# A change to a kernel

A Trainium2 kernel in raw Bass. Each change is traced through the code before it is run; then its result is given, and at the end why.

## The inputs

From the reference program:

~~~python
D_MODEL = 1024
BATCH = 1
SEQ = 256
DEPTH = 2
N_META = 16
GRID_W = 64
Q_BLOCK = 128
HEAD_DIM = 64
A_HEADS = D_MODEL // 256
A_VDIM = 2 * HEAD_DIM
B_HEADS = D_MODEL // 128
B_KV_HEADS = 2
C_HEADS = D_MODEL // 64
C_KV_HEADS = 2
WINDOW = 128
D_FF = 4 * D_MODEL
REL_BUCKETS = 32
REL_MAX_DIST = 128
REL_HEADS = A_HEADS + C_HEADS
ROPE_THETA = 10000.0
ROPE_AXIS_DIM = HEAD_DIM // 2
EPS = 1e-6
NEG_INF = -1e30
N_EVEN = (DEPTH + 1) // 2
N_ODD = DEPTH // 2
A_Q = A_HEADS * 2 * HEAD_DIM
A_K = A_HEADS * 2 * HEAD_DIM
A_V = A_HEADS * A_VDIM
B_Q = B_HEADS * HEAD_DIM
B_K = B_KV_HEADS * HEAD_DIM
B_V = B_KV_HEADS * HEAD_DIM
EVEN_SPLITS = (A_Q, A_Q + A_K, A_Q + A_K + A_V, A_Q + A_K + A_V + B_Q, A_Q + A_K + A_V + B_Q + B_K)
EVEN_IN = A_Q + A_K + A_V + B_Q + B_K + B_V
EVEN_MIX = A_HEADS * A_VDIM + B_HEADS * HEAD_DIM
C_Q = C_HEADS * HEAD_DIM
C_K = C_KV_HEADS * HEAD_DIM
ODD_SPLITS = (C_Q, C_Q + C_K)
ODD_IN = C_Q + 2 * C_K
ODD_MIX = C_HEADS * HEAD_DIM
def setup_inputs(seed=0):
    out = dict(first_inputs(seed))
    for name, value in second_inputs(seed + 1).items():
        if name != "x":
            out[name + "_2"] = value
    return out
def setup_inputs(seed=0):
    import zlib
    import numpy as np
    out = dict(_drawn_inputs(seed))
    spreads = {}
    factors = {'qk_norm': 2.93,
     'sinks': 8.0,
     'kv_norm_2': 4.58,
     'attn_norm_2': 8.0,
     'router_group_b_2': 6.098,
     'router_expert_b_2': 8.0}
    for name, (base, spread) in spreads.items():
        noise = np.random.default_rng([zlib.crc32(name.encode()), seed]).standard_normal(out[name].shape)
        drawn = base * np.exp(spread * noise) if base else spread * noise
        out[name] = __import__('jax').numpy.asarray(drawn.astype(out[name].dtype))
    for name, factor in factors.items():
        out[name] = (out[name] * factor).astype(out[name].dtype)
    return out
~~~

## The kernel

This version passes the check below. Parts that the changes do not touch are left out, as marked.

~~~python
import math
from contextlib import ExitStack
import numpy as np
import concourse.bass as bass
from concourse import mybir
F32 = mybir.dt.float32
F32R = mybir.dt.float32r
I32 = mybir.dt.int32
BF16 = mybir.dt.bfloat16
ALU = mybir.AluOpType
ACT = mybir.ActivationFunctionType
AX = mybir.AxisListType
P = 128
D = 1024
KC = D // P
META, REAL = 16, 256
T0 = META + REAL
# ... lines 18 to 23 left out
A_HEADS, C_HEADS = 4, 16
BUCKETS = 32
NREL = 2 * T0 - 1
TW = 416
RET_H = 4
EXPERTS = 16
HALF = 64
OVER = 8
PAIRS = (EXPERTS + OVER) // 2
FFB = 8
NEG = -1e30
# ... lines 35 to 49 left out
IN0 = (4, 3, 0, 1, 2)
# ... lines 51 to 56 left out
def constants():
# ... lines 58 to 107 left out
    put("pairs", np.broadcast_to(2 * np.arange(PAIRS), (P, PAIRS)))
# ... lines 109 to 117 left out
def program(nc, A, out, dbg=None):
    ctx = ExitStack()
    def sb(name, shape, dt=F32):
        return ctx.enter_context(nc.sbuf_tensor(name, shape, dt))
    def sem(name):
        return ctx.enter_context(nc.semaphore(name))
# ... lines 124 to 126 left out
        before = {}
# ... lines 128 to 135 left out
        assert key not in uses, key
# ... lines 137 to 146 left out
        plan_next((name, n), by, parts=per)
# ... lines 148 to 150 left out
    def plan_next(key, by, n=1, parts=1):
# ... lines 152 to 156 left out
    def plan_norm(i):
        plan_next(("norm", i), "act")
    def plan_sum(i, *banks):
        plan(("norm", i), "sum", *(banks or (turn[0] % 8,)), parts=0)
# ... lines 161 to 165 left out
    FIRST0 = [("kb", 0), ("vb", 0), ("qb", 0), ("qb", 1), ("qb", 2), ("qb", 3)]
# ... lines 167 to 173 left out
    COLUMN0 = {"qa": (0, 0), "ka": (1, 0), "va": (2, 0), "qb": (3, 0), "kb": (4, 0), "vb": (4, 1)}
# ... lines 175 to 177 left out
    def plan_first_stage():
        act, dve = [], ["relrow_a", "relrow_b", ("kb", 0), ("vb", 0), ("qb", 0), ("qb", 1), ("qb", 2)]
        dve += [(k, x) for x in range(2) for k in ("kdup", "krot")] + [("qb", 3), ("rot", 0)]
        act += [("norm", 0), ("headsq", 4), ("vturn", 4)] + [("headsq", n) for n in range(4)]
# ... lines 182 to 197 left out
        dve += [("ob", n) for n in range(8)]
        drained = {}
        for by, keys in (("act", act), ("dve", dve)):
# ... lines 201 to 210 left out
        def block(key):
            put(key)
            j, q = COLUMN0[key[0]]
            plan_quarter("in0", j, q + key[1], count["full"])
            uses[key]["quarter"] = len(quarters) - 1
        def half(key, first):
            n = key[1]
            if n % 2 == 0:
                uses[key]["quarter"] = len(quarters)
# ... lines 220 to 227 stand in the diff
        block(("qb", 0))
        put(("headsq", 4))
        block(("qb", 1))
        put(("vturn", 4))
        put(("headsq", 0))
        block(("qb", 2))
# ... lines 234 to 237 left out
        block(("qb", 3))
# ... lines 239 to 241 left out
        for s in range(N0 + 5):
# ... lines 243 to 248 left out
            if s in BLOCK0:
                block(BLOCK0[s])
# ... lines 251 to 261 left out
        for n in range(8):
            if n in EARLY0:
                put(("ob", n), EARLY0[n])
            else:
                put(("ob", n))
            half(("ob", n), False)
# ... lines 268 to 278 left out
    def plan_window_stage():
# ... lines 280 to 293 left out
        for by, keys in (("act", act), ("dve", dve)):
# ... lines 295 to 304 left out
        def block(key, j, q, name="in1"):
            put(key)
            plan_quarter(name, j, q, count["full"])
            uses[key]["quarter"] = len(quarters) - 1
        block(("kc", 0), 2, 0)
        plan_sum(2, 0)
        block(("vc", 0), 2, 1)
        put(("kdup1", 0), 1)
        put(("kdup1", 1), 2)
        block(("qc", 0), 0, 0)
        put(("vturn1", 0), 3)
        block(("qc", 1), 0, 1)
        for s in range(N1 + 3):
            if s < N1:
                put(("score1", s), 2 * (s % 2), 2 * (s % 2) + 1)
            if s in BLOCK1:
                block(("qc", BLOCK1[s]), BLOCK1[s] // 4, BLOCK1[s] % 4)
            if s in HALF1:
                n = HALF1[s]
                block(("out1a", n), n // 2, n % 2, "out1")
# ... lines 325 to 421 left out
            plan(("mturn", h - 2), "act", 2 + h % 2)
        if h >= 3:
            plan(("mpv", h - 3), "act", 4 + h % 2)
    turn[0] = 6
    for n in range(4):
# ... lines 427 to 432 stand in the diff
    LOADS = sorted(DENSE, key=lambda key: DENSE.index(("in1", 0) if key[0] == "in1" else key) + (key == ("in1", 2)) * -0.5)
    for key in LOADS:
        n = DENSE.index(key)
        s = recent[0]
        recent.remove(s)
        recent.append(s)
        if key[0].startswith("mlp") and key[1] < DENSE_SLOTS:
            mlp_slots.setdefault(key[0], []).append(s)
        loads[s] += 1
        tile[key] = dict(n=n, slot=s, load=loads[s], after=holder[s])
        holder[s] = key
        if key == ("ret_out", 3) or key == ("wo", 1):
            l = 0 if key[0] == "ret_out" else 1
            uses["moe", l, "tiles"] = list(holder)
            holder = [("moe", l)] * DENSE_SLOTS
            recent = [0, 3, 1, 2]
    PLAIN = {("kv", 2 + j): ("mv", j, 1) for j in range(2)}
    def tile_free(key):
        if key in PLAIN:
# ... lines 452 to 460 left out
    hT = sb("hT", [P, KC, T0])
    xn = sb("xn", [P, KC, T0])
# ... lines 463 to 469 left out
    rms = sb("rms", [P, 2, T0])
    eps = sb("eps", [P, 1])
# ... lines 472 to 482 left out
    with nc.sbuf_tensor("before_experts", [P, EXPERT_AT], F32):
        with nc.sbuf_tensor("results_high", [P, D], F32R) as yeh, \
             nc.sbuf_tensor("results_low", [P, D], F32R) as yel, \
             nc.sbuf_tensor("slot_token", [P, REAL], F32R) as oht:
            pass
    with nc.sbuf_tensor("before_rank", [P, RANK_AT], F32):
        with nc.sbuf_tensor("rank_weights", [P, 2, P], BF16) as rank_w, nc.sbuf_tensor("sel16", [P, 2, 16], BF16) as sel16:
# ... lines 490 to 492 left out
    def const(name, *dims):
        a = cst[:, CONST[name][0]:CONST[name][1]]
        return a.rearrange("p (a b) -> p a b", a=dims[0]) if dims else a
    def slot(s, k=8):
# ... lines 497 to 561 left out
    rs_ = xn[:, :, :].rearrange("p a b -> p (a b)")[:, 0:RET_H * 384].rearrange("p (a b) -> p a b", a=RET_H)
# ... lines 563 to 565 left out
    mv = area(2 * D, 2, D)
# ... lines 567 to 572 left out
    xnat = area(2 * D, 2, D)
    xn_flat = xn[:, :, :].rearrange("p a b -> p (a b)")
# ... lines 575 to 635 left out
        return T0 - 1 + q
    def keys_of(tile_, at):
        return tile_[..., at - T0 + 1:at + 1][..., ::-1]
    psum_full, act_drained, dve_drained = sem("psum_full"), sem("act_drained"), sem("dve_drained")
    folded = sem("folded")
    sum_full, sum_drained, r_ready = sem("sum_full"), sem("sum_drained"), sem("r_ready")
# ... lines 642 to 647 stand in the diff
                                                               sem("bias_a_loaded"), sem("bias_c_loaded"))
    sq_ready, xn_ready, h_normed = sem("sq_ready"), sem("xn_ready"), sem("h_normed")
    dve_chain, act_chain = sem("dve_chain"), sem("act_chain")
    late_loaded, x_squared = sem("late_loaded"), sem("x_squared")
    headsq_ready, qk_normed, rope_done = sem("headsq_ready"), sem("qk_normed"), sem("rope_done")
    lam_exp, lam_prod, eps_set, zero_col = sem("lam_exp"), sem("lam_prod"), sem("eps_set"), sem("zero_col")
    max_ready, exp_done, probs_ready = sem("max_ready"), sem("exp_done"), sem("probs_ready")
    bias_masked, meta_saved, least = sem("bias_masked"), sem("meta_saved"), sem("least")
    subsq_ready, sub_done = sem("subsq_ready"), sem("sub_done")
    hid_ready, hh_ready, hl_ready = sem("hid_ready"), sem("hh_ready"), sem("hl_ready")
    wh_ready, wl_ready = sem("wh_ready"), sem("wl_ready")
    xh_ready, xl_ready = sem("xh_ready"), sem("xl_ready")
    ret_rot, ret_sT, ret_osq, ret_y = sem("ret_rot"), sem("ret_sT"), sem("ret_osq"), sem("ret_y")
    mmax, mexp, mprob = sem("mmax"), sem("mexp"), sem("mprob")
    raw_ready, raw_squared, rtok_sq, rtok_ready = sem("raw_ready"), sem("raw_squared"), sem("rtok_sq"), sem("rtok_ready")
    rank_w_ready = sem("rank_w_ready")
    gexp_in, gexp, eexp_in, eexp = sem("gexp_in"), sem("gexp"), sem("eexp_in"), sem("eexp")
    sel_ready, route_ready, item_ready = sem("sel_ready"), sem("route_ready"), sem("item_ready")
    rows_in, slotw_in = sem("rows_in"), sem("slotw_in")
    moe = [dict((n, sem(f"moe{l}_{n}")) for n in
# ... lines 668 to 670 left out
    moe_w = [[sem(f"moe{l}_w{s}") for s in range(SLOTS)] for l in range(2)]
    out_ready, out_saved = sem("out_ready"), sem("out_saved")
    def from_use(name, per):
        return lambda c: (dve_drained, uses[name, c // per]["drained"])
    def from_mlp(l):
        m = MLP[l]
        per = KC // m["nd"]
        return lambda c: (dve_drained, m["dve"] + m["nd"] * (FFB - 1) + c // per + 1)
    def from_moe(l):
        return lambda c: (dve_drained, uses["moe_acc", l, c // 2]["drained"])
    NORMS = [
        (0, T0, 0, lambda c: (x_loaded, 16)), (0, T0, 1, from_use("ob", 1)), (0, T0, 2, from_mlp(0)),
        (META, REAL, 3, from_use("out1", 2)), None,
        (META, REAL, 5, from_mlp(1)), None,
        (META, REAL, 7, from_moe(0)), None, None, (META, REAL, 10, from_moe(1)),
    ]
    sq_base, xn_base, a, b = {}, {}, 0, 0
    for i, n in enumerate(NORMS):
        if n is None:
            continue
# ... lines 691 to 697 left out
    SPLITS = ["norm0", "att0", "norm1", "norm2", "att1", "norm3", "norm5", "ret", "norm7", "xq", "moba"]
# ... lines 699 to 702 left out
    def quarter_view(key, q):
        name, j = key
        if name in ("out0", "out1"):
            return slot(tile[key]["slot"])[:, 4 * (q // 2):4 * (q // 2) + 4, 2 * P * (q % 2):2 * P * (q % 2) + 2 * P]
        if name == "ret_in" and 4 <= j < 8:
            return slot(tile[key]["slot"])[:, 2 * q:2 * q + 2, :]
        down = name.startswith("mlp") and (j == 2 * FFB - 1 or (j > 0 and j % 2 == 0))
        k = 4 if down else 8
        return slot(tile[key]["slot"], k)[:, :, TILE // k // 4 * q:TILE // k // 4 * (q + 1)]
    def split_view(w, key, c):
        k = quarter_view(key, 0).shape[1]
# ... lines 714 to 717 left out
        return 2 if key[0] in ("ret_qk", "ret_g", "ret_out", "mk", "mq", "wo") else 1
# ... lines 719 to 721 left out
    block = ctx.enter_context(nc.Block())
    @block.sync
    def _(sp):
        def load(key, pairs=None):
            t = tile[key]
            if t["after"] is not None:
                if t["after"][0] == "moe":
                    sp.wait_ge(moe[t["after"][1]]["pe"], pairs * 6 + pe_read[t["slot"] % 3])
                else:
                    sp.wait_ge(*tile_free(t["after"]))
            sp.dma_start(ring[:, t["slot"], :], A["w_dense"][t["n"], :, :]).then_inc(w_full[t["slot"]], 16)
        late = CONST["decay"][0]
        def load_mlp(l):
            name = f"mlp{l}"
            for j in range(4):
                load((name, j))
            if l == 1:
                sp.wait_ge(psum_full, uses["turn1", N1 - 1]["full"])
                sp.dma_start(cst[:, late:], A["constants"][:, late:]).then_inc(late_loaded, 16)
            first = tile[name, 0]["n"]
            with sp.Fori(1, FFB // 2) as i:
                for j in range(4):
                    sp.wait_ge(wl_ready, i * 16 + (MLP[l]["quarter"] + 4 * j + 4 - 16))
                    sp.dma_start(ring[:, mlp_slots[name][j], :],
                                 A["w_dense"][bass.ds(i * 4 + (first + j), 1), :, :].rearrange("a p n -> p (a n)")
                                 ).then_inc(w_full[mlp_slots[name][j]], 16)
        def load_experts(l):
            held = uses["moe", l, "tiles"]
            def take_slot(s):
                sp.wait_ge(*(tile_free(held[s]) if s < DENSE_SLOTS else (psum_full, read[segment_end[l] - 1])))
            def load_pair(wait, row):
                for w in range(3):
                    for x in range(2):
                        s = 3 * x + w
                        wait(s)
                        sp.dma_start(ring[:, s, :],
                                     A["w_expert"][l, bass.ds(row(x) + w, 1), :, :].rearrange("a p n -> p (a n)")
                                     ).then_inc(moe_w[l][s], 16)
            for w in range(3):
                for x in range(2):
                    take_slot(3 * x + w)
                    sp.dma_start(ring[:, 3 * x + w, :], A["w_expert"][l, 3 * x + w, :, :]).then_inc(
                        moe_w[l][3 * x + w], 16)
            def taken(p):
                return lambda s: sp.wait_ge(moe[l]["pe"], p * 6 + pe_read[s % 3])
            with sp.Fori(1, EXPERTS // 2 - 1) as p:
                load_pair(taken(p), lambda x: p * 6 + 3 * x)
            sp.wait_ge(route_ready, l + 1)
            sp.wait_ge(item_ready, l + 1)
            pairs = sp.value_load(pairs_i[0:1, 0:1], min_val=EXPERTS // 2, max_val=PAIRS)
            with sp.Fori(EXPERTS // 2 - 1, pairs) as p:
                e = [sp.value_load(expert_i[0:1, bass.ds(p * 2 + (x - EXPERTS + 2), 1)], min_val=0, max_val=EXPERTS - 1)
                     for x in range(2)]
                load_pair(taken(p), lambda x: e[x] * 3)
# ... lines 776 to 783 stand in the diff
                sp.dma_start(onehot_table, A["rel_table"][:, :]).then_inc(oneh_loaded, 16)
                sp.dma_start(onehot[:, 0:NREL], A["onehot"][:, :]).then_inc(oneh_loaded, 16)
            if key == ("in0", IN0[2]):
                sp.dma_start(cst[:, 2 * P:late], A["constants"][:, 2 * P:late]).then_inc(tables_loaded, 16)
            if key[0].startswith("mlp"):
# ... lines 789 to 795 stand in the diff
        for c in range(KC):
            sp.wait_ge(out_ready, c + 1)
            sp.dma_start(out[c * P:(c + 1) * P, :], xn[:, c, META:T0]).then_inc(out_saved, 16)
# ... lines 799 to 806 stand in the diff
        pool.wait_ge(relrow_saved, 16)
        src = bass.AP(A["scratch"].tensor, 0, [[1, P], [NREL, A_HEADS], [1, TW]])
        pool.dma_start(bias_a, src).then_inc(bias_a_loaded, 16)
        def squares(l):
            m = MLP[l]
            cols = slice(0, m["T"])
            per = 4 // m["nu"]
            before = FFB * MLP[0]["nu"] if l else 0
            r2 = rms[:, 1, cols].unsqueeze(1).to_broadcast([P, per, m["T"]])
# ... lines 816 to 830 left out
        def fold(i):
            c0, T, _, _ = NORMS[i]
            for x in range(2 if i == 5 else 1):
                part = squares2 if x else xn[:, :, c0:c0 + T]
# ... lines 835 to 841 left out
        pool.wait_ge(dve_drained, uses["ob", 7]["drained"])
        src = bass.AP(A["scratch"].tensor, A_HEADS * NREL, [[1, P], [NREL, C_HEADS], [1, TW]])
# ... lines 844 to 867 left out
    @block.tensor
    def _(pe):
        def take(key):
            for e, n in uses[key]["before"].items():
                pe.wait_ge(drained[e], n)
            return psum[:, uses[key]["banks"][0], :] if len(uses[key].get("banks", [0])) == 1 else None
        def got(key):
            pe.wait_ge(drained[uses[key]["by"]], uses[key]["drained"])
        def weights(key):
            t = tile[key]
            pe.wait_ge(w_full[t["slot"]], 16 * t["load"])
            return slot(t["slot"])
# ... lines 880 to 883 left out
        def columns(key, high, low, T, split=None):
            o = take(key)
# ... lines 886 to 895 left out
        def rows(key, w, first, n, x, a, b):
            o = take(key)
# ... lines 898 to 901 left out
        def norm(i):
            c0, T, _, _ = NORMS[i]
            o = take(("norm", i))
            for c in range(KC):
                pe.wait_ge(sq_ready, sq_base[i] + c + 1)
                mm = pe.matmul(o[:, 0:T], const("ones"), xn[:, c, c0:c0 + T], start=(c == 0), stop=(c == KC - 1))
            mm.then_inc(psum_full, 1)
        def sums(i):
            c0, T, _, _ = NORMS[i]
            o = take(("norm", i))
            for x in range(2 if i == 5 else 1):
                pe.wait_ge(folded, FOLDS[i] + 7 * x + 7)
                mm = pe.matmul(o[:, x * T:x * T + T], const("ones"), squares2[:, 0, :] if x else xn[:, 0, c0:c0 + T],
                               start=True, stop=True)
# ... lines 916 to 927 stand in the diff
            pe.matmul(o[:, 0:T0], const("blk64"), xn[:, n, :], start=True, stop=True).then_inc(psum_full, 1)
        def turn_values(j):
            o = take(("vturn", j))
            got(("va", j) if j < 4 else ("vb", 0))
            for kt, (a, b) in enumerate(KT):
                mm = pe.transpose(o[0:b - a, kt * P:(kt + 1) * P], vT[:, 1 if j == 4 else j % 2, a:b], const("ident"))
            mm.then_inc(psum_full, 1)
        def rotate_queries(n):
            o = take(("rot", n))
            pe.wait_ge(qk_normed, n + 2)
            pe.matmul(o[:, 0:T0], const("rotq"), qb[:, n, :], start=True, stop=True).then_inc(psum_full, 1)
        def scores0(s):
# ... lines 940 to 948 left out
            take(("score0", s))
# ... lines 950 to 953 left out
        def turn0(s):
            j, t = UNITS0[s]
            a, b = QT[t]
            take(("turn0", s))
            pe.wait_ge(probs_ready, s + 1)
            for m in range(1 if j < 4 else 2):
                for kt, (ka, kb) in enumerate(KT):
                    mm = pe.transpose(psum[0:kb - ka, 4 + m, kt * P:kt * P + b - a], S0[0:b - a, s % 3, m, ka:kb],
                                      const("ident")[0:b - a, 0:b - a])
            mm.then_inc(psum_full, 1)
        def values0(j):
            o = take(("pv0", j))
            got(("vturn", min(j, 4)))
            got(("turn0", max(u for u, (i, _) in enumerate(UNITS0) if i == j)))
            for kt, (ka, kb) in enumerate(KT):
                for m in range(1 if j < 4 else 2):
                    if j < 4:
                        mm = pe.matmul(o[:, 0:T0], va[0:kb - ka, kt, P * j:P * j + P], pT[0:kb - ka, j % 2, kt, 0, :],
                                       start=(kt == 0), stop=(kt == 2))
                    else:
                        g = 64 * ((j - 4) // 2)
                        mm = pe.matmul(o[64 * m:64 * m + 64, 0:T0], vb[0:kb - ka, kt, g:g + 64],
                                       pT[0:kb - ka, j % 2, kt, m, :], start=(kt == 0), stop=(kt == 2))
            mm.then_inc(psum_full, 1)
        def subln(h):
            o = take(("subln", h))
            pe.wait_ge(subsq_ready, h + 1)
            pe.matmul(o[:, 0:T0], const("ones"), sub_sq[:, h % 2, :], start=True, stop=True).then_inc(psum_full, 1)
        def half_product(key, chunks, first, last):
            o = take(key) if first else psum[:, uses[key]["banks"][0], :]
            c0 = uses[key]["quarter"]
            pe.wait_ge(wl_ready, c0 + 1)
            for k in chunks:
                i = k - 4 if k >= 4 else k + 4
                pe.wait_ge(xl_ready, split_base["att0"] + i + 1)
                w = slice(2 * P * (k % 4) + P * (key[1] % 2), 2 * P * (k % 4) + P * (key[1] % 2) + P)
                mm = three(o[:, 0:T0], c0, 0, w, xh[:, k, :], xl[:, k, :], first and k == chunks[0], last and k == chunks[-1])
# ... lines 991 to 996 stand in the diff
            pe.matmul(o[0:A_HEADS + C_HEADS, 0:b - a], onehot_table, onehot[:, a:b], start=True,
                      stop=True).then_inc(psum_full, 1)
        columns(("vb", 0), xh, xl, T0)
        columns(("qb", 0), xh, xl, T0)
        pe.wait_ge(tables_loaded, 16)
# ... lines 1002 to 1007 left out
        for x in range(2):
            for key, m in (("kdup", f"dup{x}"), ("krot", f"rot{x}")):
                o = take((key, x))
# ... lines 1011 to 1016 left out
        for s in range(N0 + 5):
# ... lines 1018 to 1025 left out
            if s == 28:
                half_product(("ob", 0), range(3), True, False)
                half_product(("ob", 1), range(3), True, False)
# ... lines 1029 to 1036 left out
        for n in (2, 3, 4):
            half_product(("ob", n), range(3), True, False)
        for n in range(5):
            half_product(("ob", n), (3,), False, True)
        for n in range(5, 8):
            half_product(("ob", n), range(4), True, True)
        def mlp(l):
# ... lines 1044 to 1083 left out
            got(("norm", 2 * l + 1))
# ... lines 1085 to 1100 left out
        for x in range(2):
            o = take(("kdup1", x))
            pe.matmul(o[:, 0:T0], const(f"dup{x}"), kcraw, start=True, stop=True).then_inc(psum_full, 1)
        def queries1(j):
            o = take(("qc", j))
# ... lines 1106 to 1110 left out
        def scores1(s):
# ... lines 1112 to 1114 left out
            take(("score1", s))
# ... lines 1116 to 1119 left out
        def turn1(s):
            take(("turn1", s))
            pe.wait_ge(probs_ready, N0 + s + 1)
            for m in range(2):
                for kt, (ka, kb) in enumerate(KT):
                    mm = pe.transpose(psum[0:kb - ka, 4 + m, kt * P:kt * P + P], S1[:, s % 3, m, 1 + ka:1 + kb], const("ident"))
# ... lines 1126 to 1259 left out
        def experts(l):
            M = moe[l]
# ... lines 1262 to 1272 left out
            before, ones = rank_w[:, 0, :], rank_w[:, 1, :]
# ... lines 1274 to 1277 left out
            pe.matmul(o[:, 32:48], ones, sel16[:, 1, :], start=False, stop=True).then_inc(psum_full, 1)
# ... lines 1279 to 1298 left out
            take(("gather", l))
# ... lines 1300 to 1302 left out
            o = take(("rows", l))
            pe.wait_ge(rows_in, l + 1)
            pe.matmul(o, const("ones"), dg[:, :, :, :].rearrange("p a b q -> p (a b q)"), start=True,
                      stop=True).then_inc(psum_full, 1)
            o = take(("slotw", l))
# ... lines 1308 to 1319 left out
            pairs = pe.value_load(pairs_i[0:1, 0:1], min_val=EXPERTS // 2, max_val=PAIRS)
            with pe.Fori(0, pairs) as p:
                pe.wait_ge(M["xe_act"], p + 1)
                pe.wait_ge(M["xe_dve"], p + 1)
                for g in range(2):
                    for x in range(2):
                        pe.wait_ge(moe_w[l][3 * x + g], p * 16 + 16)
                    for k in range(KC):
                        mm = both([slot(g), slot(3 + g)], g, xe, k, slice(0, 512), k == 0, k == KC - 1)
# ... lines 1329 to 1341 left out
                for f in range(4):
                    for half in range(2):
                        mm = both([slot(2, 4), slot(5, 4)], 2 + half, hmid, f, slice(512 * half, 512 * half + 512),
                                  f == 0, f == 3)
                mm.then_inc(M["pe"], 1)
            pe.wait_ge(M["y_low"], pairs + 1)
            pe.wait_ge(M["oht"], pairs + 1)
            scatter(True)
        experts(0)
        def turned(name, n, raw):
            o = take((name + "rot", n))
# ... lines 1353 to 1362 left out
        for j in range(2):
            w = weights(("kv", 2 + j))
            for tt in range(2):
                rows(("mv", j, tt), w, 0, 512, xn, META + tt * P, META + (tt + 1) * P)
# ... lines 1367 to 1373 left out
        for h in range(8 + 3):
            if h < 8:
                o = take(("mscore", h))
                pe.matmul(o[:, 0:P], mq[:, h, 0:P], mk[:, h, 0:P], start=True, stop=True)
                pe.matmul(o[:, P:384], mq[:, h, P:REAL], mk[:, h, :], start=True, stop=True).then_inc(psum_full, 1)
            if 2 <= h < 10:
                g = h - 2
                o = take(("mturn", g))
# ... lines 1382 to 1385 left out
            if h >= 3:
                g = h - 3
                o = take(("mpv", g))
# ... lines 1389 to 1392 left out
        for n in range(4):
            if n == 3:
                take(("logit", 1))
# ... lines 1396 to 1398 left out
        norm(10)
    @block.scalar
    def _(act):
# ... lines 1402 to 1410 left out
        def drain(key, dst, src, func=ACT.Copy, **kw):
            full(key)
            act.activation(dst, src(full(key)) if callable(src) else src, func, **kw).then_inc(act_drained, 1)
        act.dma_start(sinks, A["sinks"][:, :]).then_inc(small_loaded, 16)
        act.dma_start(lamv, A["lam"][:, :].rearrange("p (a b) -> p a b", a=4)).then_inc(small_loaded, 16)
        act.dma_start(router[:, :, :], A["router"][:, :, :]).then_inc(small_loaded, 16)
        done, segment = [0], [0]
        def split_weights(upto, last_down=None):
            while done[0] < min(upto, segment_end[segment[0]]):
# ... lines 1420 to 1425 stand in the diff
                if c == segment_end[0]:
                    act.wait_ge(moe[0]["pe"], last_down)
                act.activation(split_view(wh, (name, j), c), quarter_view((name, j), q), ACT.Copy).then_inc(wh_ready, 1)
                done[0] += 1
        def stay_ahead(key):
            split_weights(uses[key]["quarter"] + quarters_of(key) + AHEAD)
        def split_input(name, pieces, src, dst, ready):
# ... lines 1433 to 1437 left out
        def norm(i):
            c0, T, _, src = NORMS[i]
            for c in range(KC):
                act.wait_ge(*src(c))
                act.activation(xn[:, c, c0:c0 + T], hT[:, c, c0:c0 + T], ACT.Square).then_inc(sq_ready, 1)
            act.activation(warm, eps[:, 0:1], ACT.Sqrt)
            o = full(("norm", i))
            act.activation(rms[:, 0, 0:T], o[:, 0:T], ACT.Sqrt, bias=eps[:, 0:1], scale=1.0 / D).then_inc(act_drained, 1)
        def spread(i, last_read, quarter):
            c0, T, g, src = NORMS[i]
            act.wait_ge(*last_read)
            for c in range(KC):
                act.wait_ge(*src(c))
                act.activation(xh[:, c, c0:c0 + T], hT[:, c, c0:c0 + T], ACT.Copy,
                               scale=gain[:, 8 * g + c:8 * g + c + 1]).then_inc(xh_ready, 1)
            for c in range(KC):
                act.activation(xn[:, c, c0:c0 + T], hT[:, c, c0:c0 + T], ACT.Square).then_inc(sq_ready, 1)
            split_weights(quarter + AHEAD + 1)
            if i == 5:
                for c in range(KC):
                    act.activation(squares2[:, c, :], hT[:, c, c0:c0 + T], ACT.Square,
                                   scale=gain[:, 8 * 4 + c:8 * 4 + c + 1]).then_inc(sq_ready, 1)
        def root(i):
            _, T, _, _ = NORMS[i]
            act.wait_ge(sum_full, SUMS[i])
            o = psum[:, uses["norm", i]["banks"][0], :]
            act.activation(rms[:, 0, 0:T], o[:, 0:T], ACT.Sqrt, bias=eps[:, 0:1], scale=1.0 / D).then_inc(sum_drained, 1)
# ... lines 1465 to 1475 stand in the diff
            act.wait_ge(dve_drained, uses[("qb", n) if n < 4 else ("kb", 0)]["drained"])
            act.activation(xn[:, n, :], qb[:, n, :] if n < 4 else kraw, ACT.Square).then_inc(headsq_ready, 1)
        def root_heads(n):
            drain(("headsq", n), head_rms[:, n, :], lambda o: o[:, 0:T0], ACT.Sqrt, bias=eps[:, 0:1], scale=1.0 / DH)
        def values_turned(j):
            o = full(("vturn", j))
# ... lines 1482 to 1487 stand in the diff
        stay_ahead(("qb", 0))
        square_heads(0)
        root_heads(4)
        stay_ahead(("qb", 1))
        square_heads(1)
# ... lines 1493 to 1501 left out
        def exponentials(s):
# ... lines 1503 to 1511 left out
            for m in range(2):
                ins = act.activation(S0[0:n, s % 3, m, :], src[0:n, m, 0:T0], ACT.Exp, bias=nm[0:n, s % 2, m:m + 1],
                                     scale=0.125 if j >= 4 else -1.0, accum_out=rsum[0:n, s % 2, m:m + 1])
# ... lines 1515 to 1518 left out
        def turned0(s):
# ... lines 1520 to 1523 left out
            M = 1 if j < 4 else 2
# ... lines 1525 to 1529 left out
        def square_output(h):
# ... lines 1531 to 1533 left out
            act.activation(sub_sq[:, h % 2, :], xn[:, h, :], ACT.Square).then_inc(subsq_ready, 1)
        for s in range(N0 + 5):
# ... lines 1536 to 1546 left out
            if s == SPLIT0:
                act.wait_ge(psum_full, uses["va", 3]["full"])
                split_input("att0", 4, xn[:, 4:8, :], xh[:, 4:8, :],
# ... lines 1550 to 1552 left out
            for h in SUBLN0.get(s, ()):
                drain(("subln", h), sub_rms[:, h, :], lambda o: o[:, 0:T0], ACT.Sqrt, bias=eps[:, 0:1], scale=1.0 / P)
            if s in (24, 27):
                for h in ((0, 1) if s == 24 else (2,)):
                    act.wait_ge(sub_done, h + 1)
                    act.activation(xh[:, h, :], xn[:, h, :], ACT.Copy).then_inc(xh_ready, 1)
            if 2 <= s < N0 + 2:
                turned0(s - 2)
            if pv0(s) is not None:
                drain(("pv0", pv0(s)), xn[:, pv0(s), :], lambda o: o[:, 0:T0])
        act.wait_ge(sub_done, 4)
        act.activation(xh[:, 3, :], xn[:, 3, :], ACT.Copy).then_inc(xh_ready, 1)
        for n in range(8):
            stay_ahead(("ob", n))
        def mlp(l):
# ... lines 1568 to 1572 left out
            def split(x, i):
                key = (name, x // 4)
                act.wait_ge(w_full[tile[key]["slot"]], i * 16 + 16 * tile[key]["load"])
                act.wait_ge(psum_full, mlp_read(l, x - 4, i))
                act.activation(split_view(wh, key, m["quarter"] + x), quarter_view(key, x % 4),
# ... lines 1578 to 1604 left out
            def static(b):
                return lambda q: split_weights(m["quarter"] + 4 + 8 * b + q + 1 + AHEAD)
            for q in range(4):
                split_weights(m["quarter"] + q + 1 + AHEAD)
# ... lines 1609 to 1630 left out
        for s in range(N1 + 3):
# ... lines 1632 to 1637 left out
            if s < N1:
                act.wait_ge(dve_drained, uses["score1", s]["drained"])
                for m in range(2):
                    ins = act.activation(S1[:, s % 3, m, :], S1[:, s % 3, m, :], ACT.Exp, bias=nm[:, s % 2, m:m + 1],
                                         scale=-1.0, accum_out=rsum[:, s % 2, m:m + 1])
                ins.then_inc(exp_done, 1)
            for c in SPLIT1.get(s, ()):
                act.wait_ge(act_drained, uses["pv1", c]["drained"])
                act.wait_ge(psum_full, uses["qc", 7]["full"])
                act.activation(xh[:, c, META:T0], xn[:, c, META:T0], ACT.Copy).then_inc(xh_ready, 1)
# ... lines 1648 to 1654 left out
            if pv1(s) is not None:
                drain(("pv1", pv1(s)), xn[:, pv1(s), META:T0], lambda o: o[:, 0:REAL])
        act.wait_ge(act_drained, uses["pv1", 7]["drained"])
        act.activation(xh[:, 7, META:T0], xn[:, 7, META:T0], ACT.Copy).then_inc(xh_ready, 1)
# ... lines 1659 to 1663 left out
        for n in range(8):
            stay_ahead(("ret_qk", n))
            if n == 1:
# ... lines 1667 to 1669 left out
                act.activation(rms[:, 0, 0:REAL], rms[:, 0, 0:REAL], ACT.Sqrt).then_inc(both_summed, 1)
                act.activation(rms4, o[:, 0:REAL], ACT.Sqrt, bias=eps[:, 0:1], scale=1.0 / D).then_inc(sum_drained, 1)
        for j in range(4):
            stay_ahead(("ret_v", j))
            drain(("ret_v", j), rv[:, :, 512 * j:512 * j + 512], lambda o: o)
# ... lines 1675 to 1682 left out
        for h in range(RET_H + 1):
# ... lines 1684 to 1687 left out
            if h >= 1:
# ... lines 1689 to 1691 left out
                drain(("ret_sq", g), rms[:, g % 2, 0:REAL], lambda o: o[:, 0:REAL], ACT.Sqrt, bias=eps[:, 0:1],
                      scale=1.0 / 512)
# ... lines 1694 to 1698 left out
        def router_squares(name, first):
            for n in range(4):
                stay_ahead((name, first + n))
                act.wait_ge(dve_drained, uses[name, first + n]["drained"])
                act.activation(raw2[:, 2 * n:2 * n + 2, :], hT[:, 2 * n:2 * n + 2, META:T0],
# ... lines 1704 to 1707 left out
        def experts(l):
            M = moe[l]
            act.activation(warm, eps[:, 0:1], ACT.Sqrt)
            act.wait_ge(rtok_sq, 2 * l + 1)
            act.activation(rtok, rtok, ACT.Sqrt).then_inc(rtok_sq, 1)
            act.wait_ge(rtok_ready, l + 1)
            for n in range(4):
                drain(("nat", l, n), xnat[:, n // 2, 512 * (n % 2):512 * (n % 2) + 512], lambda o: o,
                      scale=rtok[:, n // 2:n // 2 + 1])
# ... lines 1717 to 1727 left out
            pairs = act.value_load(pairs_i[0:1, 0:1], min_val=EXPERTS // 2, max_val=PAIRS)
            with act.Fori(0, pairs) as p:
# ... lines 1730 to 1736 left out
                act.activation(yeh[:, :].rearrange("p (h n) -> p h n", h=2), psum[:, 2:4, :], ACT.Copy,
                               scale=wcur[:, 0:1]).then_inc(M["y_high"], 1)
            return pairs * 6 + 5
        last_down = experts(0)
        segment[0] = 1
        split_weights(segment_end[0] + AHEAD, last_down)
        spread(7, (psum_full, uses["moe_acc", 0, 3]["full"]), uses["mk", 0]["quarter"])
        for n in range(4):
# ... lines 1745 to 1749 left out
            drain(("mk", n), mtmp[:, n % 2, :], lambda o: o)
        for j in range(2):
            for tt in range(2):
                drain(("mv", j, tt), mv[:, tt, 512 * j:512 * j + 512], lambda o: o)
            if j == 0:
                act.wait_ge(psum_full, uses["mk", 3]["full"])
                for c in range(KC):
                    act.activation(xh[:, c, META:T0], hT[:, c, META:T0], ACT.Copy,
                                   scale=gain[:, 8 * 8 + c:8 * 8 + c + 1]).then_inc(xh_ready, 1)
        for n in range(4):
            stay_ahead(("mq", n))
            act.wait_ge(rope_done, 6 + 4 + n - 1)
            drain(("mq", n), mtmp[:, n % 2, :], lambda o: o)
        for h in range(9):
            if h < 8:
                act.wait_ge(dve_drained, uses["mscore", h]["drained"])
                for t, (a, b) in enumerate(((0, P), (P, 384))):
                    ins = act.activation(mS[:, h % 3, a:b], mS[:, h % 3, a:b], ACT.Exp, bias=nm[:, h % 2, t:t + 1],
                                         scale=-1.0, accum_out=rsum[:, h % 2, t:t + 1])
                ins.then_inc(mexp, 1)
            if h >= 1:
                drain(("mturn", h - 1), mpT[:, (h - 1) % 2, :], lambda o: o[:, 0:384])
            for g in ([h - 2] if h >= 2 else []) + ([7] if h == 8 else []):
                drain(("mpv", g), xn[:, g, META:T0], lambda o: o[:, 0:REAL])
        split_input("moba", KC, xn[:, :, META:T0], xh[:, :, META:T0],
# ... lines 1775 to 1777 left out
        norm(10)
    @block.vector
    def _(v):
# ... lines 1781 to 1792 left out
        def split_weights(upto):
            while done[0] < min(upto, segment_end[segment[0]]):
                c = done[0]
                name, j, q = quarters[c]
                v.wait_ge(wh_ready, c + 1)
                v.tensor_tensor(split_view(wl, (name, j), c), quarter_view((name, j), q),
                                split_view(wh, (name, j), c).bitcast(F32), ALU.subtract).then_inc(wl_ready, 1)
                done[0] += 1
        def stay_ahead(key):
            split_weights(uses[key]["quarter"] + quarters_of(key) + AHEAD)
        def low(name, c, src, high, dst):
            v.wait_ge(xh_ready, split_base[name] + c + 1)
            v.tensor_tensor(dst[:, c, :], src[:, c, :], high[:, c, :].bitcast(F32), ALU.subtract).then_inc(xl_ready, 1)
        def norm(i):
            c0, T, g, _ = NORMS[i]
            drained_by_act(("norm", i))
            link(v.reciprocal(rms[:, 1, 0:T], rms[:, 0, 0:T]))
            for c in range(KC):
# ... lines 1811 to 1818 stand in the diff
                                       op0=ALU.mult, op1=ALU.subtract).then_inc(xl_ready, 1)
        def mean_square(i):
            T = NORMS[i][1]
            v.wait_ge(sum_full, SUMS[i])
            v.tensor_scalar(rms[:, 0, 0:T], psum[:, uses["norm", i]["banks"][0], 0:T], 1.0 / D, EPS, ALU.mult,
                            ALU.add).then_inc(sum_drained, 1)
            v.wait_ge(sum_drained, SUMS[i])
            v.reciprocal(rms[:, 1, 0:T], rms[:, 0, 0:T]).then_inc(r_ready, 1)
        def normed(i):
            c0, T, g, _ = NORMS[i]
            v.wait_ge(sum_drained, SUMS[i])
            v.reciprocal(rms[:, 1, 0:T], rms[:, 0, 0:T]).then_inc(r_ready, 1)
            v.wait_ge(r_ready, INVERSE[i])
            for c in range(KC):
                v.scalar_tensor_tensor(out=xn[:, c, c0:c0 + T], in0=hT[:, c, c0:c0 + T],
                                       scalar=gain[:, 8 * g + c:8 * g + c + 1], in1=rms[:, 1, 0:T],
                                       op0=ALU.mult, op1=ALU.mult).then_inc(xn_ready, 1)
# ... lines 1836 to 1843 stand in the diff
        H = A_HEADS + C_HEADS
        v.tensor_scalar(relrow[:, 0:512], full("relrow_a")[0:H, :], 8.0, None, ALU.mult).then_inc(dve_drained, 1)
        v.tensor_scalar(relrow[:, 512:NREL], full("relrow_b")[0:H, 0:NREL - 512], 8.0, None, ALU.mult).then_inc(dve_drained, 1)
        v.wait_ge(dve_drained, 2)
        v.sem_inc(relrow_ready, 1)
        def evict(key):
# ... lines 1850 to 1852 left out
            dst = {"qa": lambda: qka[:, n, :], "ka": lambda: qka[:, 4 + n, :], "qb": lambda: qb[:, n, :], "kb": lambda: kraw,
                   "va": lambda: vT[:, n % 2, :], "vb": lambda: vT[:, 1, :]}[name]()
            v.tensor_tensor(dst, full(key)[:, 0:T0], rms[:, 1, :], ALU.mult).then_inc(dve_drained, 1)
# ... lines 1856 to 1874 left out
        stay_ahead(("kb", 0))
        evict(("kb", 0))
# ... lines 1877 to 1898 left out
        def maxima(s):
# ... lines 1900 to 1909 left out
            for m in range(2):
                ins = v.tensor_tensor_reduce(out=S0[0:n, s % 3, m, :], in0=o[0:n, m, 0:T0], in1=b, scale=-0.125,
# ... lines 1912 to 1926 left out
        def subnorm(h):
            drained_by_act(("subln", h))
            link(v.reciprocal(sub_rms[:, h, :], sub_rms[:, h, :]))
            link(v.tensor_scalar(xn[:, h, :], xn[:, h, :], gain[:, SUBLN:SUBLN + 1], 1.0 - (0.8 - 0.6 * math.exp(0.0)),
                                 ALU.mult, ALU.mult))
            v.tensor_tensor(xn[:, h, :], xn[:, h, :], sub_rms[:, h, :], ALU.mult).then_inc(sub_done, 1)
        def low_output(k):
            v.wait_ge(xh_ready, split_base["att0"] + (k - 4 if k >= 4 else k + 4) + 1)
            v.tensor_tensor(xl[:, k, :], xn[:, k, :], xh[:, k, :].bitcast(F32), ALU.subtract).then_inc(xl_ready, 1)
        def residual(key, c, per, T, c0):
            o = full(key)
            v.tensor_tensor(hT[:, c:c + per, c0:T0], hT[:, c:c + per, c0:T0],
# ... lines 1939 to 1968 left out
        for n in range(8):
            stay_ahead(("ob", n))
# ... lines 1971 to 2031 left out
        v.reciprocal(rms[:, 1, :], rms[:, 0, :]).then_inc(r_ready, 1)
        v.wait_ge(r_ready, INVERSE[2])
        v.tensor_tensor(kcraw, full(("kc", 0))[:, 0:T0], rms[:, 1, :], ALU.mult).then_inc(dve_drained, 1)
        stay_ahead(("vc", 0))
        v.tensor_tensor(vcraw, full(("vc", 0))[:, 0:T0], rms[:, 1, :], ALU.mult).then_inc(dve_drained, 1)
        for x in range(2):
            v.tensor_copy(kc[:, x, 1:SW], full(("kdup1", x))[:, 0:T0]).then_inc(dve_drained, 1)
        def evict1(j):
            stay_ahead(("qc", j))
            v.tensor_tensor(qc[:, j, :], full(("qc", j))[:, 0:REAL], rms[:, 1, META:T0], ALU.mult).then_inc(dve_drained, 1)
# ... lines 2042 to 2164 left out
        def router_input(key, l, c):
            v.wait_ge(dve_drained, uses[key]["drained"])
            for x in (c, c + 1):
                g = 8 * [6, 9][l] + x
                v.tensor_scalar(xn[:, x, META:T0], hT[:, x, META:T0], gain[:, g:g + 1], None, ALU.mult).then_inc(raw_ready, 1)
# ... lines 2170 to 2176 left out
        def experts(l):
            M = moe[l]
            v.tensor_copy(rank_w[:, 0, :], const("before"))
            v.tensor_copy(rank_w[:, 1, :], const("ones")).then_inc(rank_w_ready, 1)
# ... lines 2181 to 2183 left out
            v.tensor_scalar(rtok, o[:, 40:42], 1.0 / D, EPS, ALU.mult, ALU.add).then_inc(rtok_sq, 1)
# ... lines 2185 to 2245 left out
            link(v.tensor_scalar(np12, const("pairs"), total, None, ALU.is_lt))
# ... lines 2247 to 2278 left out
            pairs = v.value_load(pairs_i[0:1, 0:1], min_val=EXPERTS // 2, max_val=PAIRS)
# ... lines 2280 to 2339 left out
        for h in range(8):
# ... lines 2341 to 2343 left out
            for t, (a, b) in enumerate(((0, P), (P, 384))):
                ins = v.tensor_tensor_reduce(out=mS[:, h % 3, a:b], in0=o[:, a:b], in1=const("causal")[:, a:b],
                                             scale=-float(P) ** -0.5, scalar=-NEG, op0=ALU.add, op1=ALU.min,
# ... lines 2347 to 2370 left out
def kernel(**inputs):
# ... lines 2372 to 2416 left out
    A, maps = {}, {}
    for name, v in arrays.items():
        v = np.ascontiguousarray(v)
        maps[name + "_dram"] = v
        A[name] = nc.dram_tensor(name + "_dram", v.shape, mybir.dt.from_np(v.dtype), kind="ExternalInput").ap()
    A["scratch"] = nc.dram_tensor("scratch_dram", (A_HEADS + C_HEADS, NREL), F32, kind="Internal").ap()
# ... lines 2423 to 2426 left out
~~~

## The check

Each version is built for the chip and then run in the instruction-level simulator with its race detector on. The run must end, and the outputs must be finite and agree with the reference within bounds. A version can fail by a data race, a semaphore race, a deadlock, NaN or inf, wrong values, a read of memory that it has not written, or a refusal by the build. The simulator fills memory that was never written with NaN and refuses most reads of bytes that still belong to an earlier tile.

## Change 1, to the kernel above

~~~diff
--- before.py
+++ after.py
@@ -220,8 +220,8 @@
                 plan_quarter("out0", n // 4, 2 * first + n % 4 // 2, count["full"] + 1)
             else:
                 uses[key]["quarter"] = uses[key[0], n - 1]["quarter"]
+        block(("kb", 0))
         put(("norm", 0), 5)
-        block(("kb", 0))
         put("relrow_a", 4)
         put("relrow_b", 3)
         block(("vb", 0))
@@ -427,6 +427,7 @@
         plan_columns("wo", n, "dve", 2, n // 2, 2 * (n % 2))
     plan_moe(1)
     plan_norm(10)
+    FIRST_TILE = ("in0", IN0[0])
     recent = list(range(DENSE_SLOTS))
     tile, loads, holder = {}, [0] * DENSE_SLOTS, [None] * DENSE_SLOTS
     mlp_slots = {}
@@ -642,6 +643,7 @@
     drained = {"act": act_drained, "dve": dve_drained, "sum": sum_drained}
     pool_squared, gate_scaled, both_summed = sem("pool_squared"), sem("gate_scaled"), sem("both_summed")
     w_full = [sem(f"w_full{s}") for s in range(DENSE_SLOTS)]
+    second_loaded, rest_loaded = sem("second_loaded"), sem("rest_loaded")
     x_loaded, const_loaded, small_loaded = sem("x_loaded"), sem("const_loaded"), sem("small_loaded")
     oneh_loaded, tables_loaded, gains_loaded = sem("oneh_loaded"), sem("tables_loaded"), sem("gains_loaded")
     relrow_ready, relrow_saved, bias_a_loaded, bias_c_loaded = (sem("relrow_ready"), sem("relrow_saved"),
@@ -776,8 +778,14 @@
             return pairs
         pe_read = {0: 6 - 6, 1: 7 - 6, 2: 11 - 6}
         pairs = None
-        sp.dma_start(hT[:, :, :], A["x"][:, :, :]).then_inc(x_loaded, 16)
         sp.dma_start(gain[:, :], A["gains"][:, :]).then_inc(gains_loaded, 16)
+        for a in (0, 4):
+            sp.dma_start(hT[:, a:a + 4, :], A["x"][:, a:a + 4, :]).then_inc(rest_loaded if a else x_loaded, 16)
+        t = tile[FIRST_TILE]
+        for q in range(2):
+            sp.dma_start(quarter_view(FIRST_TILE, q),
+                         A["w_dense"][t["n"], :, :].rearrange("p (k n) -> p k n", k=8)[:, :, P * q:P * q + P]
+                         ).then_inc(second_loaded if q else w_full[t["slot"]], 16)
         sp.dma_start(cst[:, 0:2 * P], A["constants"][:, 0:2 * P]).then_inc(const_loaded, 16)
         for key in LOADS:
             if key == ("in0", IN0[1]):
@@ -789,7 +797,8 @@
                 if key[1] == 0:
                     load_mlp(int(key[0][-1]))
                 continue
-            load(key, pairs)
+            if key != FIRST_TILE:
+                load(key, pairs)
             if key == ("ret_out", 3):
                 pairs = load_experts(0)
         load_experts(1)
@@ -799,8 +808,8 @@
         sp.wait_ge(out_saved, 16 * KC)
     @block.gpsimd
     def _(pool):
-        pool.wait_ge(x_loaded, 16)
         for c in range(KC):
+            pool.wait_ge(rest_loaded if c >= 4 else x_loaded, 16)
             pool.tensor_tensor(xn[:, c, :], hT[:, c, :], hT[:, c, :], ALU.mult).then_inc(x_squared, 1)
         pool.wait_ge(relrow_ready, 1)
         pool.dma_start(A["scratch"][:, :], relrow[:, 0:NREL]).then_inc(relrow_saved, 16)
@@ -916,12 +925,6 @@
             mm.then_inc(sum_full, 1)
         KT = [(0, P), (P, 2 * P), (2 * P, T0)]
         QT = [(META, META + P), (META + P, T0), (0, META)]
-        pe.wait_ge(const_loaded, 16)
-        o = take(("norm", 0))
-        for c in range(KC):
-            pe.wait_ge(x_squared, c + 1)
-            mm = pe.matmul(o[:, 0:T0], const("ones"), xn[:, c, :], start=(c == 0), stop=(c == KC - 1))
-        mm.then_inc(psum_full, 1)
         def heads_square(n):
             o = take(("headsq", n))
             pe.wait_ge(headsq_ready, 1 if n == 4 else n + 2)
@@ -991,6 +994,12 @@
             if last:
                 mm.then_inc(psum_full, 1)
         columns(("kb", 0), xh, xl, T0, "norm0")
+        pe.wait_ge(const_loaded, 16)
+        o = take(("norm", 0))
+        for c in range(KC):
+            pe.wait_ge(x_squared, c + 1)
+            mm = pe.matmul(o[:, 0:T0], const("ones"), xn[:, c, :], start=(c == 0), stop=(c == KC - 1))
+        mm.then_inc(psum_full, 1)
         pe.wait_ge(oneh_loaded, 32)
         for key, a, b in (("relrow_a", 0, 512), ("relrow_b", 512, NREL)):
             o = take(key)
@@ -1420,6 +1429,8 @@
                 c = done[0]
                 name, j, q = quarters[c]
                 t = tile[name, j]
+                if (name, j) == FIRST_TILE and q == 1:
+                    act.wait_ge(second_loaded, 16)
                 act.wait_ge(w_full[t["slot"]], 16 * t["load"])
                 if c >= 4:
                     act.wait_ge(psum_full, read[c - 4])
@@ -1465,11 +1476,12 @@
         act.wait_ge(eps_set, 1)
         act.activation(warm, eps[:, 0:1], ACT.Sqrt)
         act.wait_ge(gains_loaded, 16)
-        act.wait_ge(x_loaded, 16)
         for c in range(KC):
+            if c % 4 == 0:
+                act.wait_ge(rest_loaded if c else x_loaded, 16)
+            if c == 4:
+                split_weights(1)
             act.activation(xh[:, c, :], hT[:, c, :], ACT.Copy, scale=gain[:, c:c + 1]).then_inc(xh_ready, 1)
-        split_weights(1)
-        drain(("norm", 0), rms[:, 0, :], lambda o: o[:, 0:T0], ACT.Sqrt, bias=eps[:, 0:1], scale=1.0 / D)
         KT = [(0, P), (P, 2 * P), (2 * P, T0)]
         QT = [(META, META + P), (META + P, T0), (0, META)]
         def square_heads(n):
@@ -1482,6 +1494,8 @@
             dst = va[:, :, P * j:P * j + P] if j < 4 else vb
             act.activation(dst[:, 0:2, :], o[:, 0:2 * P].rearrange("p (k d) -> p k d", k=2), ACT.Copy)
             act.activation(dst[0:META, 2, :], o[0:META, 2 * P:3 * P], ACT.Copy).then_inc(act_drained, 1)
+        split_weights(2)
+        drain(("norm", 0), rms[:, 0, :], lambda o: o[:, 0:T0], ACT.Sqrt, bias=eps[:, 0:1], scale=1.0 / D)
         split_weights(AHEAD)
         stay_ahead(("vb", 0))
         square_heads(4)
@@ -1811,8 +1825,8 @@
                 v.scalar_tensor_tensor(out=xn[:, c, c0:c0 + T], in0=hT[:, c, c0:c0 + T],
                                        scalar=gain[:, 8 * g + c:8 * g + c + 1], in1=rms[:, 1, 0:T],
                                        op0=ALU.mult, op1=ALU.mult).then_inc(out_ready if i == 10 else xn_ready, 1)
-        def spread(name, c0, T, g):
-            for c in range(KC):
+        def spread(name, c0, T, g, chunks=range(KC)):
+            for c in chunks:
                 v.wait_ge(xh_ready, split_base[name] + c + 1)
                 v.scalar_tensor_tensor(out=xl[:, c, c0:c0 + T], in0=hT[:, c, c0:c0 + T],
                                        scalar=gain[:, 8 * g + c:8 * g + c + 1], in1=xh[:, c, c0:c0 + T].bitcast(F32),
@@ -1836,8 +1850,11 @@
         v.memset(eps[:, :], EPS).then_inc(eps_set, 1)
         v.wait_ge(gains_loaded, 16)
         v.wait_ge(x_loaded, 16)
-        spread("norm0", 0, T0, 0)
+        spread("norm0", 0, T0, 0, range(4))
         split_weights(1)
+        v.wait_ge(rest_loaded, 16)
+        spread("norm0", 0, T0, 0, range(4, KC))
+        split_weights(2)
         drained_by_act(("norm", 0))
         link(v.reciprocal(rms[:, 1, :], rms[:, 0, :]))
         split_weights(AHEAD)
~~~

### Trace

1. Hunks in order.
 - Plan: `block(("kb", 0))` now precedes `put(("norm", 0), 5)`, so full counts 1 and 2 swap between them.
 - `FIRST_TILE = ("in0", IN0[0])`, which is ("in0", 4).
 - Two new semaphores, `second_loaded` and `rest_loaded`.
 - SP: `gain` goes first; `hT` loads in halves of 4 chunks; two quarters of the first tile go into its ring slot; the constants follow.
 - SP loop: `load` is skipped for `FIRST_TILE`.
 - Pool: the wait is chosen per chunk.
 - PE: the norm 0 product moves from before to after `columns(("kb", 0)...)`.
 - ACT: a `second_loaded` wait for quarter 1; the `xh` loop is split around `split_weights(1)`; `split_weights(2)` and then the norm 0 drain come later.
 - DVE: `spread` takes `chunks`, in two halves with splits between.

2. Plan against PE order. The PE must raise `psum_full` in the planned order. The plan now reads kb = 1, norm = 2, relrow_a = 3, relrow_b = 4. The PE code reads `columns(("kb", 0)...)`, then the moved norm product with `mm.then_inc(psum_full, 1)`, then the relrow loop. These agree. MATMULs complete in program order, as the Trainium skill's TensorE page states, so the count identifies the product. The norm matmul gives one increment, as before.

3. Drained counts. The `act` and `dve` lists in `plan_first_stage` are not edited. The DVE list still begins relrow_a, relrow_b, kb, and the DVE code still drains the two relrows and then runs `evict(("kb", 0))`. The literal `v.wait_ge(dve_drained, 2)` keeps its meaning. On ACT, norm 0 is still the first drain, before `headsq 4`.

4. Bank question: can kb and norm now block each other over a bank? Norm keeps bank 5, and the relrows keep 4 and 3. kb has no explicit bank, and the lines that choose it (201 to 210) are left out. Only if kb were given bank 5 would norm's `take` wait for a kb drain that itself follows norm on DVE. The printed lines show no such choice. kb comes first of its group and the explicit banks 5, 4 and 3 look set apart from it, but this stays a small residue.

5. First tile shapes. `quarter_view(("in0", 4), q)` has k = 8 and gives `[:, :, TILE // 8 // 4 * q : ...]`. The `out0` branch covers 8 rows of 2·2P = 512 columns, so TILE = 4096 and a quarter is 128 columns: [128, 8, 128]. The source is `rearrange("p (k n) -> p k n", k=8)[:, :, P * q:P * q + P]`, also [128, 8, 128], at the same positions in the row. Partitions stay in dim 0 on both sides. A DMA has 128·8 runs of 512 bytes over 16 engines, 64 each, far below 65,535.
 Dtype: the view is subtracted against `split_view(wh, ...).bitcast(F32)` without a bitcast of its own, so it is F32 like the weights; no cast is asked of SP.

6. Do the unloaded quarters 2 and 3 get read? `COLUMN0` has `"kb": (4, 0), "vb": (4, 1)` and no other entry with j = 4. The widths support it: B_K = 128 and B_V = 128 fill just two quarters. The splits read only quarters that were planned, so no read reaches columns 256 to 511 of that tile before the slot's next full load.

7. Semaphore counts for the slot. Quarter 0 raises `w_full[slot]` by 16, which is what the skipped `load` gave; later loads still add 16 each and `16 * t["load"]` holds. Quarter 1 raises `second_loaded`, so the two flying DMAs do not share a count; the DMA page warns of exactly that sharing. The two `hT` halves also have separate semaphores.

8. ACT's reading of quarter 1. FIRST0 begins kb, vb, and the plan's blocks follow that order, so c = 0 is (4, 0) and c = 1 is (4, 1). At c = 1, `act.wait_ge(second_loaded, 16)` stands before the activation. DVE reads the same quarter only after `v.wait_ge(wh_ready, c + 1)`, raised by that activation's completion. So the DMA is ordered before both readers. The slot's next loader waits on `tile_free`, whose body is left out; it stood for this tile's consumers, which are unchanged.

9. `hT` halves. ACT: c = 0 waits `x_loaded`; c = 4 waits `rest_loaded`, before chunk 4 is read. DVE: `x_loaded` precedes chunks 0 to 3, and `v.wait_ge(rest_loaded, 16)` precedes `range(4, KC)`. Pool: c = 0 to 3 wait `x_loaded`, 4 to 7 wait `rest_loaded`. Does another `x_loaded` waiter then read chunks 4 to 7? `NORMS[0]` names `(x_loaded, 16)` for every c, but the printed calls of the ACT `norm` and `spread` that use it are for other indices; the first stage has its own loop here. Later `hT` writers on DVE follow DVE's own `rest_loaded` wait.

10. Deadlock walk.
 - SP issues gain, both hT halves, both quarters and the constants with no wait.
 - ACT: xh 0 to 3; rest; split 0 (`w_full` 16, wh 1); xh 4 to 7; split 1 (`second_loaded`, wh 2); then waits norm full, `psum_full` ≥ 2.
 - DVE: xl 0 to 3; split 0 after wh 1; xl 4 to 7 after xh 8; split 1 after wh 2; then waits norm's drain.
 - PE: kb needs wl 1 and xh, xl up to 8, all produced before either engine waits on norm. Then norm needs `const_loaded` and `x_squared` 8; Pool needs only the hT loads.
 - PE raises 2, ACT drains, DVE goes on. relrow waits `oneh_loaded`, whose load on SP does not depend on norm in the printed lines. kb's eviction needs `rms[:, 1, :]`, which follows.
 No cycle appears.

11. Weight ring reuse. For c ≥ 4 ACT waits `psum_full` ≥ `read[c - 4]`. `plan_quarter` records `count["full"]` after `put`, so kb's is now 1, and kb is the first product done. The overwrite of entry 0 still follows its last reader. `split_weights(AHEAD)` after the norm drain sees psum_full ≥ 2 already.

12. `xn`: Pool writes the squares, PE reads them for norm later than before. The next ACT writer, `square_heads(4)`, writes `xn[:, 4, :]` after the norm drain in ACT order, and that drain waited for the norm matmul's completion. `rms[:, 0, :]` is written by that drain; DVE reads it after `drained_by_act(("norm", 0))`.

13. Remaining: `const("ones")` is used after `const_loaded` still. `gain` is awaited on ACT and DVE. The `chunks` default leaves other `spread` calls the same, and `xl_ready` rises in the order 1 to 8. `FIRST_TILE` is defined before every engine body. Two semaphores are added; the full total cannot be formed.

14. Weighing. The riskiest new access is the split of quarter 1, closed by `act.wait_ge(second_loaded, 16)`; the next is chunks 4 to 7, closed by `rest_loaded` on all three engines. The residue is kb's unseen bank. The forecast is a pass.

Verdict before the run: it passes the check (chance of passing: 88 in 100).

### Result

The version passed the check.

## Why change 1 passed

A near version failed with a semaphore race:

~~~text
SemaphoreRace: Activation (I-8538) waits for semaphore $114 x_loaded >= 16, which can be met by SP (I-53) (incremented it to 16) and also by SP (I-54) (incremented it to 32): on hardware the wait may pass after either.
~~~

From that version to this one (the hunks that bear on the fault; 3 others are left out):

~~~diff
--- before.py
+++ after.py
@@ -644,4 +644,5 @@
     pool_squared, gate_scaled, both_summed = sem("pool_squared"), sem("gate_scaled"), sem("both_summed")
     w_full = [sem(f"w_full{s}") for s in range(DENSE_SLOTS)]
+    second_loaded, rest_loaded = sem("second_loaded"), sem("rest_loaded")
     x_loaded, const_loaded, small_loaded = sem("x_loaded"), sem("const_loaded"), sem("small_loaded")
     oneh_loaded, tables_loaded, gains_loaded = sem("oneh_loaded"), sem("tables_loaded"), sem("gains_loaded")
@@ -780,10 +781,10 @@
         sp.dma_start(gain[:, :], A["gains"][:, :]).then_inc(gains_loaded, 16)
         for a in (0, 4):
-            sp.dma_start(hT[:, a:a + 4, :], A["x"][:, a:a + 4, :]).then_inc(x_loaded, 16)
+            sp.dma_start(hT[:, a:a + 4, :], A["x"][:, a:a + 4, :]).then_inc(rest_loaded if a else x_loaded, 16)
         t = tile[FIRST_TILE]
         for q in range(2):
             sp.dma_start(quarter_view(FIRST_TILE, q),
                          A["w_dense"][t["n"], :, :].rearrange("p (k n) -> p k n", k=8)[:, :, P * q:P * q + P]
-                         ).then_inc(w_full[t["slot"]], 16)
+                         ).then_inc(second_loaded if q else w_full[t["slot"]], 16)
         sp.dma_start(cst[:, 0:2 * P], A["constants"][:, 0:2 * P]).then_inc(const_loaded, 16)
         for key in LOADS:
@@ -1429,5 +1430,7 @@
                 name, j, q = quarters[c]
                 t = tile[name, j]
-                act.wait_ge(w_full[t["slot"]], 16 * t["load"] - (16 if (name, j) == FIRST_TILE and q == 0 else 0))
+                if (name, j) == FIRST_TILE and q == 1:
+                    act.wait_ge(second_loaded, 16)
+                act.wait_ge(w_full[t["slot"]], 16 * t["load"])
                 if c >= 4:
                     act.wait_ge(psum_full, read[c - 4])
@@ -1476,5 +1479,5 @@
         for c in range(KC):
             if c % 4 == 0:
-                act.wait_ge(x_loaded, 4 * c + 16)
+                act.wait_ge(rest_loaded if c else x_loaded, 16)
             if c == 4:
                 split_weights(1)
@@ -1847,7 +1850,8 @@
         v.memset(eps[:, :], EPS).then_inc(eps_set, 1)
         v.wait_ge(gains_loaded, 16)
-        v.wait_ge(x_loaded, 32)
+        v.wait_ge(x_loaded, 16)
         spread("norm0", 0, T0, 0, range(4))
         split_weights(1)
+        v.wait_ge(rest_loaded, 16)
         spread("norm0", 0, T0, 0, range(4, KC))
         split_weights(2)
~~~

The place most easily broken is the load that was one DMA on one semaphore and is now two in flight. In this version each half of `hT` has its own semaphore: `.then_inc(rest_loaded if a else x_loaded, 16)`. Every reader picks by chunk: Pool with `pool.wait_ge(rest_loaded if c >= 4 else x_loaded, 16)`, ACT at c = 0 and c = 4, and DVE with `v.wait_ge(rest_loaded, 16)` before `range(4, KC)`.

The near version sent both halves to `x_loaded`. ACT's `act.wait_ge(x_loaded, 4 * c + 16)` asks for 16 at c = 0, and the message says SP (I-53) or SP (I-54) can meet it. They are likely the DMAs for chunks 0 to 3 and 4 to 7. The Trainium skill's DMA page gives the rule: each engine posts its own +1, so two DMAs sharing a semaphore can fill a count before the first has landed. ACT could then read stale chunks.

The two first-tile quarters had the same form on `w_full[t["slot"]]`, with a wait 16 lower for q = 0. The message does not name that pair; `second_loaded` separates it here. The order of `kb` and norm 0 agrees between plan and PE code, so `psum_full` still identifies each product.

On a chip. No chip run of this version is shown, and a pass in the simulator leaves that open.

The trace in hindsight. Step 7 decided it: separate semaphores for the `hT` halves and for the quarters, with the DMA page's warning on shared counts; steps 8 and 9 closed the readers. Recounted: each quarter is 128 columns, 128·8 runs of 512 bytes, 64 per engine; kb is full count 1 and norm 2; `xl_ready` runs 1 to 8. Step 4 rested on the left-out bank choice for kb, step 8 on the left-out body of `tile_free`, and step 6 on left-out column code for the unread quarters. The pass settles for the simulator that kb and norm do not block each other over a bank.

To carry over. When a change splits one DMA into several in flight, check that no wait for a partial count sits on a semaphore that both raise, unless the increment it does not count is ordered after the wait or after the increments it counts, and that each reader waits on the semaphore of the piece it reads, or for something from which that piece's completion follows, such as an increment by an instruction that stands behind such a wait, as DVE does here with `wh_ready`.
